# A change to a kernel

A Trainium2 kernel in raw Bass. Each change is traced through the code before it is run; then its result is given, and at the end why.

## The inputs

From the reference program:

~~~python
D_MODEL = 1024
BATCH = 1
SEQ = 256
DEPTH = 2
GRID_W = 64
NA_HEADS = 8
NA_HEAD_DIM = 64
NA_WIDTH = NA_HEADS * NA_HEAD_DIM
NA_WIN_R = 8
NA_WIN_C = 16
DA_HEADS = 4
DA_HEAD_DIM = 64
DA_V_DIM = 2 * DA_HEAD_DIM
DA_WIDTH = DA_HEADS * DA_V_DIM
MIX_WIDTH = NA_WIDTH + DA_WIDTH
IN_COLS = 4 * NA_WIDTH + 4 * DA_WIDTH
Q_BLOCK = 128
T5_BUCKETS = 32
T5_MAX_EXACT = 8
T5_MAX_DIST = 128
NORM_EPS = 1e-6
SUBLN_EPS = 1e-5
N_MEM = 256
N_MIXERS = 3
HEAD_DIM = 64
MIX_HEADS = 12
MIX_WIDTH_2 = MIX_HEADS * HEAD_DIM
XA_HEADS = 4
XA_WIDTH = XA_HEADS * HEAD_DIM
OUT_IN = MIX_WIDTH_2 + XA_WIDTH
ROPE_THETA = 500000.0
ROT_DIM = HEAD_DIM // 4
LN_EPS = 1e-5
RMS_EPS = 1e-6
DEEPNORM_ALPHA = (2.0 * DEPTH) ** 0.25
DEEPNORM_BETA = (8.0 * DEPTH) ** -0.25
NSA_KV_HEADS = 4
NSA_GROUP = MIX_HEADS // NSA_KV_HEADS
NSA_KV_WIDTH = NSA_KV_HEADS * HEAD_DIM
CMP_LEN = 32
CMP_STRIDE = 16
CMP_HIDDEN = 128
SEL_BLOCK = 64
SEL_TOPK = 16
WINDOW = 512
NSA_QBLOCK = 32
MLA_Q_RANK = 256
MLA_V = 64
def setup_inputs(seed=0):
    out = dict(first_inputs(seed))
    for name, value in second_inputs(seed + 1).items():
        if name != "x":
            out[name + "_2"] = value
    return out
def setup_inputs(seed=0):
    import zlib
    import numpy as np
    out = dict(_drawn_inputs(seed))
    spreads = {}
    factors = {'norm_g': 3.612,
     'na_rpb': 4.175,
     'subln_g': 8.0,
     'final_g': 4.54,
     'nsa_cmp_pe_2': 5.167,
     'mla_q_norm_2': 8.0,
     'mla_kv_norm_2': 8.0,
     'moe_b_grp_2': 7.693,
     'moe_b_exp_2': 6.194}
    for name, (base, spread) in spreads.items():
        noise = np.random.default_rng([zlib.crc32(name.encode()), seed]).standard_normal(out[name].shape)
        drawn = base * np.exp(spread * noise) if base else spread * noise
        out[name] = __import__('jax').numpy.asarray(drawn.astype(out[name].dtype))
    for name, factor in factors.items():
        out[name] = (out[name] * factor).astype(out[name].dtype)
    return out
~~~

## The kernel

This version passes the check below. Parts that the changes do not touch are left out, as marked.

~~~python
import math
from contextlib import ExitStack
import concourse.bass as bass
# ... lines 4 to 9 stand in the diff
AX = mybir.AxisListType
P = 128
S = 256
D = 1024
NC = D // P
NEG = -1.0e30
LOW = -3.0e38
# ... lines 17 to 22 stand in the diff
NBLK = -(-S // CAP)
def I(fn, *args, **kw):
    return lambda: fn(*args, **kw)
class Queue:
    def __init__(self, sem):
        self.sem = sem
# ... lines 29 to 31 left out
    def wait(self, *toks):
        for tok in toks:
            for sem, value in tok:
                if self.known.get(id(sem), 0) < value:
                    self.known[id(sem)] = value
                    self.todo.append(lambda e, sem=sem, value=value: e.wait_ge(sem, value))
    def run(self, fn, *toks):
        self.wait(*toks)
        self.n += 1
        sem = self.sem
        self.todo.append(lambda e: fn().then_inc(sem, 1))
        return [(sem, self.n)]
    def quiet(self, fn, *toks):
        self.wait(*toks)
        self.todo.append(lambda e: fn())
    def dma(self, dst, src, sem, *toks):
        self.wait(*toks)
        self.todo.append(lambda e: e.dma_start(dst, src).then_inc(sem, 16))
    def flag(self, ap, most, *toks):
        box = []
        self.wait(*toks)
        self.todo.append(lambda e: box.append(e.value_load(ap, min_val=0, max_val=most)))
# ... lines 54 to 57 left out
    def end(self, limit):
        if self.n:
            self.wait([(self.sem, self.n)])
# ... lines 61 to 63 left out
        def branch(e):
            with e.If(box[0] > limit):
                for fn in body:
                    fn(e)
        self.todo.append(branch)
        if self.n:
            self.wait([(self.sem, self.n)])
        self.n += 1
        sem = self.sem
        self.todo.append(lambda e: e.sem_inc(sem, 1))
        return [(sem, self.n)]
    def emit(self, eng):
        for fn in self.todo:
            fn(eng)
class Buf:
    def __init__(self, mem):
        self.ap = mem[tuple(slice(None) for _ in mem.shape)]
        self.free = []
# ... lines 82 to 85 left out
    def get(self):
        b = self.bufs[self.i % len(self.bufs)]
        self.i += 1
        return b
def build_program(nc, T, out):
    with ExitStack() as ctx:
        def sb(name, shape, dt=F32):
            return ctx.enter_context(nc.sbuf_tensor(name, shape, dt))
        def sem(name):
            return ctx.enter_context(nc.semaphore(name))
# ... lines 96 to 107 stand in the diff
        mkT = sb("mkT", [P, 2, 2, S])
        mv = sb("mv", [P, 2, 2, S])
        gb = sb("gb", [P, 2, D])
        small = sb("small", [P, 1024])
        st = sb("st", [P, 1536])
        ident = sb("ident", [P, P])
        caus = sb("caus", [P, S])
# ... lines 115 to 121 stand in the diff
            cols[0] += n
            assert cols[0] <= 1536
            return st[:, cols[0] - n:cols[0]]
        scol = [0]
        def keep(n):
            scol[0] += n
            assert scol[0] <= 1024, scol
            return small[:, scol[0] - n:scol[0]]
        nload = [0]
        def load(pairs, *toks, q=None):
            s = sem(f"s_l{nload[0]}")
            nload[0] += 1
            for dst, src in pairs:
# ... lines 135 to 146 stand in the diff
                w_unit(src, c0, n, k * i, k)
        def by_cols(src, c0, n):
            for i in range(0, n, 256):
                w_unit(src, c0 + i, min(256, n - i))
        def kv_unit(h2):
            def f(slot):
                v = slot[:, :].rearrange("p (c k j d) -> p c k j d", c=NC, k=2, j=2)
# ... lines 154 to 165 stand in the diff
                by_rows(T["w_in"][l], 2048 * a + 1024, 512)
# ... lines 167 to 176 stand in the diff
                kv_unit(0)
                kv_unit(1)
                by_rows(w, 1280, 512)
# ... lines 180 to 195 stand in the diff
                    by_cols(T["moe_w_up_2"][l, e], 0, 512)
                if e:
# ... lines 198 to 220 stand in the diff
                fn = I(nc.tensor.matmul, out_ap, l, r, start=(i == 0), stop=(i == len(pairs) - 1))
                if i == len(pairs) - 1:
                    return pe.run(fn)
                pe.quiet(fn)
        def flip(out_ap, in_ap):
            k = in_ap.shape[0]
            return I(nc.tensor.transpose, out_ap, in_ap, ident[0:k, 0:k])
        turn = [0]
        def evac(out_ap, in_ap, *toks, scale=None, eng=None):
            turn[0] += 1
            if eng is None:
                eng = act if turn[0] % 2 else dve
            if eng is act:
                return act.run(I(nc.scalar.activation, out_ap, in_ap, ACT.Copy, scale=1.0 if scale is None else scale), *toks)
            if scale is None:
                return dve.run(I(nc.vector.tensor_copy, out_ap, in_ap), *toks)
            return dve.run(I(nc.vector.tensor_scalar, out_ap, in_ap, scale, None, ALU.mult), *toks)
        def flip_all(src, dst, nch, *toks, gain=None):
            got = []
            for c2 in range(0, nch, 2):
                n = min(2, nch - c2)
                b = ringT.get()
                pe.wait(b.free, *toks)
                for i in range(n):
                    for t in range(2):
                        fn = flip(b.ap[:, (i * 2 + t) * P:(i * 2 + t + 1) * P], src[:, t, (c2 + i) * P:(c2 + i + 1) * P])
                        if i == n - 1 and t == 1:
                            tok = pe.run(fn)
                        else:
                            pe.quiet(fn)
                if gain is None:
                    b.free = evac(dst[:, c2:c2 + n, :], b.ap[:, 0:n * S].rearrange("p (c s) -> p c s", c=n), tok)
                else:
                    for i in range(n):
                        b.free = dve.run(I(nc.vector.tensor_scalar,
# ... lines 256 to 261 stand in the diff
            return pool.run(I(nc.gpsimd.tensor_tensor, out_ap, out_ap, mhalf[0:out_ap.shape[0], 0:n], ALU.pow), t1, t_const)
        def row_rstd(src_of, n, eps, *toks):
            ssq, rstd = stat(2), stat(2)
            for t in range(2):
                junk = ringSb.get()
                tok = act.run(I(nc.scalar.activation,
                    junk.ap[:, :, :].rearrange("p a b -> p (a b)")[:, 0:n] if n <= 512 else xn.ap[:, t, 0:n],
                    src_of(t), ACT.Square, accum_out=ssq[:, t:t + 1]), junk.free, xn.free, *toks)
# ... lines 270 to 276 left out
        ng = keep(16)
        nag = keep(128)
        inv = keep(24)
        lamc = keep(2)
        t_x = load([(x[:, :, :], T["x"][0].rearrange("(t p) d -> p t d", p=P))], q=sp)
# ... lines 282 to 289 stand in the diff
                      for i, n in enumerate(names)])
        sub = gb[:, 0, 0:256]
        t_sub = load([(sub, T["subln_g"].rearrange("l d -> (l d)").partition_broadcast(P))])
        t5 = keep(4)
        oneh = ringSb.bufs[0]
        t_t5 = load([(t5[0:32, :], T["t5_table"]), (oneh.ap[0:32, :, :].rearrange("p a b -> p (a b)"), T["c_onehot"])])
        lam, t1 = [], []
        t_lams = []
        for l in range(DEPTH):
            li = 0.8 - 0.6 * math.exp(-0.3 * l)
            d2, e2, lm = stat(2), stat(2), stat(1)
            for i in range(2):
# ... lines 302 to 304 left out
                t1 = dve.run(I(nc.vector.tensor_tensor_reduce,
                    junk, lamv[:, 256 * i + 64 * l:256 * i + 64 * l + 64],
                    lamv[:, 256 * i + 128 + 64 * l:256 * i + 192 + 64 * l], 1.0, 0.0, ALU.mult, ALU.add,
                    d2[:, i:i + 1]), t_lam, t1)
            t1 = act.run(I(nc.scalar.activation, e2, d2, ACT.Exp), t1)
            t1 = dve.run(I(nc.vector.tensor_scalar, lm, e2[:, 0:1], e2[:, 1:2], li, ALU.subtract, ALU.add), t1)
            lam.append(lm)
            t_lams.append(t1)
            t_sub = pool.run(I(nc.gpsimd.tensor_scalar,
                sub[:, 128 * l:128 * l + 128], sub[:, 128 * l:128 * l + 128], 1.0 - li, None, ALU.mult), t_sub)
        def attention(jobs):
            def scores(j):
                j["E"], j["sum"], j["tE"] = [], [], []
                for q, k in j["parts"]:
                    b = ringA.get()
                    bs = b.ap.rearrange("p (t k) -> p t k", t=2)
                    pe.wait(b.free, *j["toks"])
                    for t in range(2):
                        n = P if j["causal"] and t == 0 else S
                        fn = I(nc.tensor.matmul, bs[:, t, 0:n], q(t), k[:, 0:n], start=True, stop=True)
                        tok = pe.run(fn) if t else pe.quiet(fn)
                    mx, nm, sm = stat2("mx"), stat2("nm"), stat2("sm")
                    if j["bias"]:
                        z = ringSb.get()
                        src = z.ap
# ... lines 330 to 335 left out
                    else:
                        z = b
                        src = bs
                        tok2 = dve.run(I(nc.vector.tensor_reduce, mx.ap, bs, AX.X, ALU.max), tok, mx.free)
                    tok3 = dve.run(I(nc.vector.tensor_scalar, nm.ap, mx.ap, -j["scale"], None, ALU.mult), tok2, nm.free)
                    mx.free = tok3
                    E = ringE.get()
# ... lines 343 to 352 left out
            def turned(j):
                E = j["E"][0]
# ... lines 355 to 378 left out
                pe.wait(b.free, tE)
                todo = [(0, 0), (0, 1), (1, 1)] if j["causal"] else [(0, 0), (0, 1), (1, 0), (1, 1)]
                for i, (kc, t) in enumerate(todo):
                    fn = flip(b.ap[:, (kc * 2 + t) * P:(kc * 2 + t + 1) * P], E.ap[:, t, kc * P:(kc + 1) * P])
                    tok = pe.run(fn) if i == len(todo) - 1 else pe.quiet(fn)
# ... lines 384 to 386 left out
                if j["causal"]:
                    tok = evac(pf[:, 0:S], b.ap[:, 0:S], tok, PT.free, eng=act)
                    tok = evac(pf[:, S + P:2 * S], b.ap[:, S + P:2 * S], tok, PT.free, eng=act)
# ... lines 390 to 393 left out
            def values(j):
                b = ringO.get()
                PT, dv = j["PT"], j["dv"]
                pe.wait(b.free, j["tPT"])
                for t in range(2):
                    kcs = [0] if j["causal"] and t == 0 else [0, 1]
                    tok = group([(PT.ap[:, kc, t * P:(t + 1) * P], j["v"](kc)) for kc in kcs], b.ap[:, t * dv:(t + 1) * dv])
# ... lines 401 to 410 left out
        pairs = {}
        def stat2(name):
            if name not in pairs:
                pairs[name] = Ring([Buf(stat(2)) for _ in range(4)])
            return pairs[name].get()
# ... lines 416 to 445 stand in the diff
                tk = evac(dst(t), ps, tok)
                got.extend(tk)
# ... lines 448 to 456 stand in the diff
        for l in range(DEPTH):
# ... lines 458 to 465 stand in the diff
                for h in range(4):
                    b = ringA.get()
                    t1 = group([(t5[0:32, h:h + 1].broadcast_to([32, P]), oneh.ap[0:32, :, :].rearrange("p a b -> p (a b)"))], b.ap, b.free, t_t5)
                    b.free = evac(u5[:, 512 * h:512 * h + 512], b.ap, t1)
                    t_u5 = t_u5 + b.free
                oneh.free = t1
                scr = nc.dram_tensor("t5_scratch", (P, 2048), F32, kind="Internal").ap()
                t_y = load([(scr, u5)], t_u5, q=pool)
                t_v5 = load([(v5[:, :, :], bass.AP(scr.tensor, 127, [[2047, P], [512, 4], [1, 384]]))], t_y, q=pool)
                rscr = nc.dram_tensor("rpb_scratch", (64, 2 * 8 * 7 * 128), F32, kind="Internal").ap()
# ... lines 476 to 479 left out
                                [[2 * 8 * 7 * 128 - 1, 64], [128, 6], [1, 64]]))
                        for r in range(2) for h in range(8)], t_nat, t_rp, q=pool)
            for h in range(8):
                t_bias = pool.run(I(nc.gpsimd.tensor_tensor,
                    bias[:, h], bias[:, h], nam.unsqueeze(1).broadcast_to([P, 6, 64]), ALU.add), t_b, t_const)
# ... lines 485 to 505 stand in the diff
                    gv, gv, sub[:, 128 * l:128 * l + 128].unsqueeze(1).broadcast_to([P, 4, 128]), ALU.mult), t_gate, t_sub)
            jobs = []
            t_out = []
            for h in range(8):
                def finish(ps, r, tok, h=h):
                    for t in range(2):
                        c = slice(64 * h, 64 * h + 64)
                        tk = dve.run(I(nc.vector.scalar_tensor_tensor,
                            out=y[:, t, c], in0=ps[:, t, :], scalar=r.ap[:, t:t + 1], in1=sg[:, t, c],
                            op0=ALU.mult, op1=ALU.mult), tok, t_pr, t_y)
                    r.free = tk
                    t_out.extend(tk)
                    return tk
                o, c = 64 * (h % 2), h // 2
                jobs.append(dict(
                    parts=[(lambda t, o=o, c=c: qk[o:o + 64, c, t * P:(t + 1) * P], qk[o:o + 64, 4 + c, :])],
                    bias=lambda t, h=h: bias[:, h, 2 - 2 * t:6 - 2 * t, :].rearrange("p m k -> p (m k)"),
                    causal=False, scale=1.0, lam=None, v=lambda kc, h=h: vv[:, kc, 64 * h:64 * h + 64], dv=64,
                    toks=[t_pr, t_bias], finish=finish))
            for h in range(4):
                def finish(ps, r, tok, h=h):
                    ssq, rstd = stat2("ssq"), stat2("rstd")
                    junk = ringSb.get()
                    for t in range(2):
                        tk = act.run(I(nc.scalar.activation, junk.ap[:, t, 0:128], ps[:, t, :], ACT.Square,
# ... lines 531 to 534 left out
                    c = slice(512 + 128 * h, 640 + 128 * h)
                    for t in range(2):
                        tk2 = dve.run(I(nc.vector.scalar_tensor_tensor,
                            out=y[:, t, c], in0=ps[:, t, :], scalar=rstd.ap[:, t:t + 1], in1=sg[:, t, c],
# ... lines 539 to 542 left out
                jobs.append(dict(
                    parts=[(lambda t, s=s, h=h: qk[64 * s:64 * s + 64, 8 + h, t * P:(t + 1) * P],
# ... lines 545 to 550 left out
            def add(t, half, ps, tok):
                c = slice(512 * half, 512 * half + 512)
                tk = dve.run(I(nc.vector.tensor_tensor, x[:, t, c], ps, x[:, t, c], ALU.add), tok)
                t_new.extend(tk)
                return tk
            t_new = []
            project_out(t_out, add)
            t_x = t_new
            t_y = hT.free
        rstd, tok = row_rstd(lambda t: x[:, t, :], D, 1e-6, t_x)
        t_g = load([(gb[:, 0, :], T["final_g"].partition_broadcast(P))], t_out)
        for t in range(2):
            t_x = dve.run(I(nc.vector.scalar_tensor_tensor,
                out=x[:, t, :], in0=x[:, t, :], scalar=rstd[:, t:t + 1], in1=gb[:, 0, :], op0=ALU.mult, op1=ALU.mult), tok, t_g)
        gb_free = t_x
        xn.free = tok
# ... lines 567 to 570 left out
        for l in range(DEPTH):
            g, _ = cols_T(256, memT, mkT[:, l], None, t_mT)
            got = []
# ... lines 574 to 578 left out
        t1 = load([(pos_i[:, :], T["posT"])])
        t1 = dve.run(I(nc.vector.tensor_copy, posf, pos_i[:, :]), t1)
# ... lines 581 to 598 left out
        t_trig = act.run(I(nc.scalar.activation, trig, ang, ACT.Sin), t2)
# ... lines 600 to 613 left out
        def layer_norm(i, j, t_z, z):
# ... lines 615 to 617 left out
            for t in range(2):
                bs = stat(12)
# ... lines 620 to 623 left out
            got = []
            for t in range(2):
                tk = dve.run(I(nc.vector.tensor_scalar, z[:, t, :], z[:, t, :], mv2[:, 2 * t:2 * t + 1], rstd[:, t:t + 1],
                                                           ALU.subtract, ALU.mult), tok)
                tk = dve.run(I(nc.vector.tensor_tensor, z[:, t, :], z[:, t, :], gb[:, 0, :], ALU.mult), tk, t_gl)
                got = got + dve.run(I(nc.vector.tensor_tensor, x[:, t, :], z[:, t, :], gb[:, 1, :], ALU.add), tk)
            gb_free_box[0] = got
            return got
        gb_free_box = [gb_free]
        def cross_jobs(l, q_of, t_q, t_ok, t_out):
            jobs = []
            for h in range(4):
                def finish(ps, r, tok, h=h):
                    for t in range(2):
                        c = slice(768 + 64 * h, 832 + 64 * h)
                        tk = dve.run(I(nc.vector.tensor_scalar, y[:, t, c], ps[:, t, :], r.ap[:, t:t + 1], None, ALU.mult), tok, t_ok)
                    r.free = tk
                    t_out.extend(tk)
                    return tk
                o, c = 64 * (h % 2), h // 2
                jobs.append(dict(parts=[(lambda t, o=o, c=c: q_of[o:o + 64, c, t * P:(t + 1) * P], mkT[o:o + 64, l, c, :])],
                                 bias=None, causal=False, scale=1.0, lam=None, v=lambda kc, h=h: mv[:, l, kc, 64 * h:64 * h + 64],
                                 dv=64, toks=[t_q, t_mem], finish=finish))
            return jobs
        def cbias(t):
            return caus[:, P:S] if t == 0 else caus[:, :]
        def moe(l, t_x):
            tail = v5[:, :, :].rearrange("p h m -> p (h m)")[:, 512:1536]
            rw = tail[:, 0:160].rearrange("p (c n) -> p c n", n=20)
            rb = tail[:, 160:180]
            below, ones, iota = tail[:, 192:320], tail[:, 320:448], tail[:, 448:448 + CAP]
            t_rw = load([(rw[:, :, 0:4], T["moe_w_grp_2"][l].rearrange("(c p) n -> p c n", p=P)),
                         (rw[:, :, 4:20], T["moe_w_exp_2"][l].rearrange("(c p) n -> p c n", p=P)),
# ... lines 657 to 662 stand in the diff
                tok = group([(hT.ap[:, c, t * P:(t + 1) * P], rw[:, c, :]) for c in range(NC)], b.ap[:, 20 * t:20 * t + 20], b.free, t_rw, t_T)
            t_logit = tok
            W = tail[:, 576:1024]
            used = [0]
            def tmp(*dims):
# ... lines 668 to 675 left out
            chain = [tok + t_rw + t_const]
            def v(fn):
                chain[0] = dve.run(fn, chain[0])
            lg = tmp(2, 20)
            v(I(nc.vector.tensor_tensor, lg, b.ap[:, 0:40].rearrange("p (t n) -> p t n", t=2),
                                        rb.unsqueeze(1).broadcast_to([P, 2, 20]), ALU.add))
# ... lines 682 to 686 left out
            def softmax4(src):
                m, ee, s, r, p = tmp(2), tmp(2, 4), tmp(2), tmp(2), tmp(2, 4)
                v(I(nc.vector.tensor_reduce, m, src, AX.X, ALU.max))
                v(I(nc.vector.tensor_tensor, ee, src, m.unsqueeze(2).broadcast_to([P, 2, 4]), ALU.subtract))
                chain[0] = act.run(I(nc.scalar.activation, ee, ee, ACT.Exp), chain[0])
                v(I(nc.vector.tensor_reduce, s, ee, AX.X, ALU.add))
# ... lines 693 to 726 left out
            pe.wait(b.free, chain[0])
# ... lines 728 to 742 left out
            G = qf[:, 2 * GS + 1024:6 * GS + 1024].rearrange("p (e n) -> p e n", e=4)
# ... lines 744 to 747 left out
            def block(blk, get, put, t_free, t_z):
# ... lines 749 to 780 left out
                def up(i):
                    g, e = i // 4, i % 4
                    xs = slice(CAP * g, CAP * g + CAP)
                    def product(bank):
                        for f2 in range(0, 4, 2):
                            u, w, tw = get(2 * P)
# ... lines 787 to 804 left out
                def down(i):
                    g, e = i // 4, i % 4
                    hh, hhf, t_h = state[i]
                    if e == 0:
                        pe.wait(byr[0].free, byr[1].free)
                    for f2 in range(0, 4, 2):
                        ud, wd, td = get(1024, 2)
                        pe.wait(t_h, td)
                        for half in range(2):
                            for f in range(2):
                                fn = I(nc.tensor.matmul, byr[half].ap[0:CAP, :], hhf[:, CAP * (f2 + f):CAP * (f2 + f) + CAP],
# ... lines 816 to 820 left out
                    if e == 3:
                        yg = yg2[g % 2]
                        for half in range(2):
                            t_y = act.run(I(nc.scalar.activation, yg[:, 512 * half:512 * half + 512], byr[half].ap[0:CAP, :], ACT.Copy),
# ... lines 825 to 827 left out
                def scatter(g):
                    yg = yg2[g % 2]
                    got = []
                    for t in range(2):
                        for half in range(2):
# ... lines 833 to 840 left out
                            got = got + b.free
# ... lines 842 to 854 left out
            before = [b.free for b in bufs]
# ... lines 856 to 870 left out
            def get(n, chunks=NC):
                k = state["n"]
                state["n"] += 1
                w = rooms[k % 2].rearrange("p (c n) -> p c n", n=n)
                sp.dma(w, order[k % len(order)], s_rooms[k % 2], state["free"][k % 2])
                return k, w, [(s_rooms[k % 2], 16 * (k // 2 + 1))]
# ... lines 877 to 883 left out
            for b, f in zip(bufs, before):
                b.free = f + t_past
            t_z = t_z + t_past
            hT.free = t_z
            t_nat_box[0] = t_tail[0] = t_z
            return layer_norm(l, 1, t_z, z)
        t_tail = [t_out]
        count_i = ctx.enter_context(nc.sbuf_tensor("count_i", [P, 1], I32))
        t_nat_box = [t_nat]
        def residual(l, t_out):
            t_z = []
            def add(t, half, ps, tok):
                c = slice(512 * half, 512 * half + 512)
                tk = dve.run(I(nc.vector.scalar_tensor_tensor, out=xn.ap[:, t, c], in0=x[:, t, c], scalar=ALPHA, in1=ps,
                                                              op0=ALU.mult, op1=ALU.add), tok, xn.free)
                t_z.extend(tk)
# ... lines 900 to 906 stand in the diff
        dve.wait(t_nat)
        for G in range(2):
            def use(t, ps, tok, G=G):
                dst = QN[:, t, 384 * G:384 * G + 384].rearrange("p (i g d) -> p g i d", i=3, g=2)
# ... lines 911 to 923 stand in the diff
                tk = evac(QN[:, t, 768 + 256 * k:1024 + 256 * k], ps[:, 0:256], tok, eng=act)
                t_n.extend(tk)
# ... lines 926 to 941 stand in the diff
        w1 = [weights(P, 16) for _ in range(2)]
        hid = sg[:, 0, 800:960]
        w2 = sg[:, 0, 400:528].rearrange("p (j d) -> p j d", j=2)
        t_w2 = load([(w2, T["nsa_cmp_w2_2"][0].rearrange("j n d -> n j d"))], t_trig)
        hb = stat(2)
        t_hid = []
        for j in range(2):
            b = ringA.get()
            tok = group([(w1[i // 16][1][64 * j:64 * j + 64, i % 16, :],
                          kc[64 * j:64 * j + 64, :, i:i + 241:16]) for i in range(32)], b.ap[:, 0:80], b.free,
                        w1[0][2], w1[1][2], t_pe)
            t1 = act.run(I(nc.scalar.activation, hb[:, j:j + 1], b.ap[:, 64:65], ACT.Copy), tok)
            b.free = act.run(I(nc.scalar.activation,
                hid[:, 80 * j:80 * j + 64], b.ap[:, 0:64], ACT.Silu, bias=hb[:, j:j + 1]), t1, t_trig)
            t_hid = t_hid + b.free
        for u, _, _ in w1:
            done(u, tok)
# ... lines 959 to 961 left out
        for h in range(4):
            tok = group([(hidv[:, 0, h, 0:15], w2[:, 0, :])], b.ap[0:15, 64 * h:64 * h + 64], b.free, t_hid, t_w2)
        b.free = t1 = evac(kcn[0:15, :], b.ap[0:15, 0:256], tok, t_trig, eng=act)
        t1 = rope(kcn[0:15, :].rearrange("p (t h d) -> p t h d", t=1, h=4), 4, 8, 0, sg[:, 1, 512:1024], slice(2, 3), 15, t1)
        kcT = sg[:, 1, 160:192].rearrange("p (c n) -> p c n", c=2)
        b = ringT.get()
        for c in range(2):
            tok = pe.run(flip(b.ap[:, 16 * c:16 * c + 15], kcn[0:15, 128 * c:128 * c + 128]), b.free, t1)
        b.free = t_kcT = evac(kcT[:, :, 0:15], b.ap[:, 0:32].rearrange("p (c n) -> p c n", c=2)[:, :, 0:15], tok, eng=act)
        vb = xn.ap[:, 0, 0:768].rearrange("p (c n) -> p c n", c=3)
        t_vb = pool.run(I(nc.gpsimd.memset, vb, 0.0), xn.free)
# ... lines 973 to 984 left out
        b1.free = b2.free = t_v
# ... lines 986 to 995 left out
        toks = []
# ... lines 997 to 1026 left out
        for c in range(3):
# ... lines 1028 to 1032 left out
            b.free = tok = evac(pcT, b.ap[:, 0:S], tok, pt.free)
            b = ringO.get()
            for t in range(2):
                tok2 = group([(pcT[:, t * P:(t + 1) * P], vb[:, c, :])], b.ap[:, t * S:(t + 1) * S], b.free, tok, t_v)
            pt.free = tok2
            b.free = evac(y[:, :, 256 * c:256 * c + 256], b.ap.rearrange("p (t n) -> p t n", t=2), tok2, hT.free, t_y)
            t_c = t_c + b.free
        t_oc = t_c
        xn.free = t_EC + tok2
        jobs = []
        t_out2 = []
        last = {}
        for h in range(12):
            for k in range(2):
                def finish(ps, r, tok, h=h, k=k):
                    c = slice(64 * h, 64 * h + 64)
                    for t in range(2):
                        tk = dve.run(I(nc.vector.tensor_scalar, r.ap[:, t:t + 1], r.ap[:, t:t + 1], gates[:, t, 3 * h + 1 + k:3 * h + 2 + k], None, ALU.mult), tok)
                    for t in range(2):
                        tk = dve.run(I(nc.vector.scalar_tensor_tensor,
                            out=y[:, t, c], in0=ps[:, t, :], scalar=r.ap[:, t:t + 1], in1=y[:, t, c], op0=ALU.mult, op1=ALU.add),
                            tk, t_oc, last.get(h, []))
                    r.free = tk
                    last[h] = tk
                    t_out2.extend(tk)
                    return tk
                g = h // 3
                jobs.append(dict(parts=[(qT(h), qk[64 * (g % 2):64 * (g % 2) + 64, 6 + 2 * k + g // 2, :])], bias=cbias, causal=True,
                                 scale=1.0, lam=None, v=lambda kc, k=k, g=g: vv[:, kc, 256 * k + 64 * g:256 * k + 64 * g + 64], dv=64,
                                 toks=[t_qT, t_n], finish=finish))
        jobs += cross_jobs(0, xqT, t_xq, t_y, t_out2)
        attention(jobs)
# ... lines 1065 to 1079 stand in the diff
        rk, tok2 = row_rstd(lambda t: cn[:, t, 256:384], 128, 1e-6, got)
        for t in range(2):
            dve.run(I(nc.vector.tensor_scalar, cn[:, t, 0:256], cn[:, t, 0:256], rq[:, t:t + 1], None, ALU.mult), tok1)
            t1 = dve.run(I(nc.vector.tensor_scalar, cn[:, t, 256:384], cn[:, t, 256:384], rk[:, t:t + 1], None, ALU.mult), tok2)
        cT = sg[:, 1, 192:960].rearrange("p (c s) -> p c s", c=3)
        t_cT = flip_all(cn, cT, 3, t1, t_qg, gain=qg)
        kr = xn.ap[:, :, 0:96]
        t1 = pool.run(I(nc.gpsimd.memset, kr[:, :, 0:64], 0.0), xn.free)
        t1 = t1 + act.run(I(nc.scalar.activation, kr[:, :, 64:96], cn[:, :, 384:416], ACT.Copy), got, xn.free)
        t1 = rope(kr[:, :, 64:96].rearrange("p t (h d) -> p t h d", h=1), 1, 16, 8, xn.ap[:, 0, 128:1024], slice(0, 2), P, t1)
        b = ringT.get()
        for t in range(2):
            tok = pe.run(flip(b.ap[0:96, t * P:(t + 1) * P], kr[:, t, :]), b.free, t1)
        krT = xn.ap[:, 1, 256:512]
        b.free = t_kr = evac(krT[64:96, :], b.ap[64:96, 0:S], tok, eng=act)
        QM = nat[:, 0:2304].rearrange("p (t n) -> p t n", t=2)
        t_qn = []
        for i in range(2):
            u, wq, tw = weights(576, 2)
            for k in range(2):
                c0 = 288 * k
                for t in range(2):
                    b = ringA.get()
                    tok = group([(cT[:, c, t * P:(t + 1) * P], wq[:, c, c0:c0 + 288]) for c in range(2)], b.ap[:, 0:288], b.free, tw, t_cT)
                    b.free = evac(QM[:, t, 576 * i + c0:576 * i + c0 + 288], b.ap[:, 0:288], tok, t_nat_box[0])
                    t_qn.extend(b.free)
            done(u, tok)
        u, wk, tw = weights(P, 12)
        def KT(h, p0, p1, n=1):
            m = hT.ap[p0:p1, h:h + n, :] if h < 8 else qk[p0:p1, 4 + h:4 + h + n, :]
            return m if n > 1 else m.rearrange("p a s -> p (a s)")
        t_k = []
        for h2 in range(0, 12, 2):
# ... lines 1113 to 1126 left out
        t1 = rope(QM.rearrange("p t (h d) -> p t h d", d=96)[:, :, :, 64:96], 12, 16, 8, gb.rearrange("p a b -> p (a b)"), slice(0, 2), P, t_qn, gb_free_box[0])
        gb_free_box[0] = t1
        t_q = []
        for h2 in range(0, 12, 2):
# ... lines 1131 to 1136 left out
        xn.free = t_k
        jobs = []
        t_out3 = []
        for h in range(12):
# ... lines 1141 to 1147 left out
            jobs.append(dict(parts=[(lambda t, h=h: qk[0:96, h, t * P:(t + 1) * P], KT(h, 0, 96))], bias=cbias, causal=True,
                             scale=1.0 / math.sqrt(96.0), lam=None, v=lambda kc, h=h: vv[:, kc, 64 * h:64 * h + 64], dv=64,
# ... lines 1150 to 1152 left out
        hT.free = t_out3
        t_nat_box[0] = t_q
        t_x = residual(1, t_out3)
        t_x = moe(1, t_x)
        s_out = sem("s_out")
        sp.dma(out[0].rearrange("(t p) d -> p t d", p=P), x[:, :, :], s_out, t_x)
        sp.wait([(s_out, 16)])
# ... lines 1160 to 1179 left out
def shape_constants():
# ... lines 1181 to 1185 left out
    lo = np.clip(col - 8, 0, 48)[:, None]
# ... lines 1187 to 1189 left out
    tok = (np.arange(2)[None, :] * P + np.arange(P)[:, None])[:, :, None]
# ... lines 1191 to 1230 left out
~~~

## The check

Each version is built for the chip and then run in the instruction-level simulator with its race detector on. The run must end, and the outputs must be finite and agree with the reference within bounds. A version can fail by a data race, a semaphore race, a deadlock, NaN or inf, wrong values, a read of memory that it has not written, or a refusal by the build. The simulator fills memory that was never written with NaN and refuses most reads of bytes that still belong to an earlier tile.

## Change 1, to the kernel above

~~~diff
--- before.py
+++ after.py
@@ -4,6 +4,7 @@
 import numpy as np
 from concourse import mybir
 F32 = mybir.dt.float32
+F32R = mybir.dt.float32r
 I32 = mybir.dt.int32
 ALU = mybir.AluOpType
 ACT = mybir.ActivationFunctionType
@@ -17,6 +18,7 @@
 DEPTH = 2
 ALPHA = (2.0 * DEPTH) ** 0.25
 NSLOT = 10
+NLAND = 6
 MASK_COLS = 64
 E_N = 16
 CAP = 96
@@ -96,12 +98,16 @@
         pe, dve, act, pool, sp = (Queue(sem("s_" + n)) for n in ("pe", "dve", "act", "pool", "sp"))
         banks = [Buf(ctx.enter_context(nc.psum_tensor(f"ps{i}", [P, 512], F32))) for i in range(8)]
         ringA, ringT, ringO = Ring(banks[0:4]), Ring(banks[4:6]), Ring(banks[6:8])
+        shared = [("hT", [P, NC, S]), ("xn", [P, 2, D]), ("vy", [P, 4, D])] + \
+                 [(f"w{i}", [P, 2048]) for i in range(NLAND, NSLOT)]
+        with ExitStack() as first:
+            halves = {n: first.enter_context(nc.sbuf_tensor(n + "_r", shape, F32R)) for n, shape in shared}
+        plain = {n: sb(n, shape) for n, shape in shared}
+        hT, xn, vy = Buf(plain["hT"]), Buf(plain["xn"]), plain["vy"]
+        hT_r, xn_r, vy_r = halves["hT"], halves["xn"], halves["vy"]
+        vv, y, y_r = vy[:, 0:2, :], vy[:, 2:4, :], vy_r[:, 2:4, :]
         x = sb("x", [P, 2, D])
-        hT = Buf(sb("hT", [P, NC, S]))
-        xn = Buf(sb("xn", [P, 2, D]))
         qk = sb("qk", [P, 16, S])
-        vy = sb("vy", [P, 4, D])
-        vv, y = vy[:, 0:2, :], vy[:, 2:4, :]
         sg = sb("sg", [P, 2, D])
         nat = sb("nat", [P, 3072])
         v5 = sb("v5", [P, 4, 384])
@@ -115,7 +121,8 @@
         ringSb = Ring([Buf(sb(f"sb{i}", [P, 2, S])) for i in range(3)])
         ringE = Ring([Buf(sb(f"e{i}", [P, 2, S])) for i in range(4)])
         ringP = Ring([Buf(sb(f"p{i}", [P, 2, S])) for i in range(2)])
-        slots = [sb(f"w{i}", [P, 2048]) for i in range(NSLOT)]
+        slots = [sb(f"w{i}", [P, 2048]) for i in range(NLAND)] + [plain[f"w{i}"] for i in range(NLAND, NSLOT)]
+        split_w = [halves[f"w{i}"] for i in range(NLAND, NSLOT)]
         slot_sem = [sem(f"s_w{i}") for i in range(NSLOT)]
         cols = [0]
         def stat(n):
@@ -135,12 +142,13 @@
                 (q or act).dma(dst, src, s, *toks)
             return [(s, 16 * len(pairs))]
         units = []
+        kind = ["split"]
         def w_unit(src, c0, n, k0=0, k=None):
             k = k or src.shape[0] // P
             def f(slot):
                 return [(slot[:, 0:k * n].rearrange("p (c n) -> p c n", n=n),
                          src.rearrange("(c p) n -> p c n", p=P)[:, k0:k0 + k, c0:c0 + n])]
-            units.append(f)
+            units.append((f, kind[0], k * n))
         def by_rows(src, c0, n):
             k = src.shape[0] // P // 2
             for i in range(2):
@@ -154,12 +162,12 @@
                 return [(v[:, :, k, j, :], T["nsa_w_in_2"][0].rearrange("(c p) n -> p c n", p=P)
                          [:, :, 768 + 256 * j + 128 * h2 + 64 * k:832 + 256 * j + 128 * h2 + 64 * k])
                         for j in range(2) for k in range(2)]
-            units.append(f)
+            units.append((f, kind[0], 2048))
         def cmp_unit(i):
             def f(slot):
                 return [(slot[64 * j:64 * j + 64, :].rearrange("p (l n) -> p l n", l=16),
                          T["nsa_cmp_w1_2"][0, j].rearrange("(l d) n -> d l n", d=64)[:, 16 * i:16 * i + 16]) for j in range(2)]
-            units.append(f)
+            units.append((f, kind[0], 2048))
         for l in range(DEPTH):
             for a in range(2):
                 by_cols(T["w_in"][l], 2048 * a, 1024)
@@ -167,10 +175,12 @@
                 by_rows(T["w_in"][l], 2048 * a + 1536, 512)
             for u in range(2):
                 by_rows(T["w_out"][l], 512 * u, 512)
+        kind[0] = "plain"
         for l in range(DEPTH):
             by_cols(T["mem_w_kv_2"][l], 0, 512)
         for l in range(DEPTH):
             if l == 0:
+                kind[0] = "split"
                 w = T["nsa_w_in_2"][0]
                 by_rows(w, 0, 384)
                 by_rows(w, 384, 384)
@@ -180,16 +190,21 @@
                 by_rows(w, 1792, 512)
                 w_unit(w, 2304, 36)
                 w_unit(w, 2340, 256)
+                kind[0] = "plain"
                 cmp_unit(0)
                 cmp_unit(1)
             else:
+                kind[0] = "split"
                 by_rows(T["mla_w_in_2"][0], 0, 416)
                 w_unit(T["mla_w_in_2"][0], 416, 256)
+                kind[0] = "plain"
                 w_unit(T["mla_w_uq_2"][0], 0, 576)
                 w_unit(T["mla_w_uq_2"][0], 576, 576)
                 w_unit(T["mla_w_ukv_2"][0], 0, 1536)
+            kind[0] = "split"
             for u in range(2):
                 by_rows(T["w_out_2"][l], 512 * u, 512)
+            kind[0] = "wide"
             for e in range(E_N + 1):
                 if e < E_N:
                     by_cols(T["moe_w_gate_2"][l, e], 0, 512)
@@ -198,23 +213,55 @@
                     by_rows(T["moe_w_down_2"][l, e - 1], 0, 1024)
         landed = [0] * NSLOT
         ready = {}
+        at = {}
+        fetched = [0]
         taken = [0]
-        def fetch(u, toks):
-            if u < len(units):
-                k = u % NSLOT
-                for dst, src in units[u](slots[k]):
+        pair_free = [[], []]
+        def fetch(k, toks):
+            u = fetched[0]
+            if u < len(units) and (k < NLAND or units[u][1] == "wide"):
+                fetched[0] += 1
+                for dst, src in units[u][0](slots[k]):
                     sp.dma(dst, src, slot_sem[k], toks)
                     landed[k] += 16
                 ready[u] = [(slot_sem[k], landed[k])]
+                at[u] = k
+            elif k >= NLAND:
+                pair_free[(k - NLAND) // 2] = pair_free[(k - NLAND) // 2] + toks
+        def widen():
+            before = [pair_free[0], pair_free[1]]
+            pair_free[0] = pair_free[1] = []
+            for k in range(NLAND, NSLOT):
+                fetch(k, before[(k - NLAND) // 2])
         def weights(n=None, chunks=NC):
             u = taken[0]
             taken[0] += 1
-            w = slots[u % NSLOT]
+            w = slots[at[u]]
             if n:
                 w = w[:, 0:chunks * n].rearrange("p (c n) -> p c n", n=n)
             return u, w, ready[u]
         def done(u, toks):
-            fetch(u + NSLOT, toks)
+            fetch(at[u], toks)
+        parted = {}
+        def split_unit(u):
+            if u < len(units) and units[u][1] == "split" and u not in parted:
+                i = len(parted) % 2
+                hi, lo = split_w[2 * i], split_w[2 * i + 1]
+                n = units[u][2]
+                w = slots[at[u]]
+                tok = act.run(I(nc.scalar.activation, hi[:, 0:n], w[:, 0:n], ACT.Copy), ready[u], pair_free[i])
+                tok = dve.run(I(nc.vector.tensor_tensor, lo[:, 0:n], w[:, 0:n], hi[:, 0:n].bitcast(F32), ALU.subtract), tok)
+                pair_free[i] = []
+                done(u, tok)
+                parted[u] = (i, hi, lo, tok)
+        def split_weights(n, chunks=NC):
+            u = taken[0]
+            taken[0] += 1
+            split_unit(u)
+            split_unit(u + 1)
+            i, hi, lo, tok = parted[u]
+            hi, lo = (w[:, 0:chunks * n].rearrange("p (c n) -> p c n", n=n) for w in (hi, lo))
+            return i, hi, lo, tok
         def group(pairs, out_ap, *toks):
             pe.wait(*toks)
             for i, (l, r) in enumerate(pairs):
@@ -256,6 +303,37 @@
                             dst[:, c2 + i, :], b.ap[:, i * S:(i + 1) * S], gain[:, c2 + i:c2 + i + 1], None, ALU.mult), tok)
                 got = got + b.free
             return got
+        def flip_split(src, lo, *toks, gain=None):
+            got = []
+            lo4 = lo.rearrange("p t (c s) -> p c t s", s=P)
+            for c2 in range(0, NC, 2):
+                b = ringT.get()
+                pe.wait(b.free, *toks)
+                for i in range(2):
+                    for t in range(2):
+                        fn = flip(b.ap[:, (i * 2 + t) * P:(i * 2 + t + 1) * P], src[:, t, (c2 + i) * P:(c2 + i + 1) * P])
+                        tok = pe.run(fn) if i + t == 2 else pe.quiet(fn)
+                if gain is None:
+                    tok = act.run(I(nc.scalar.activation, hT_r[:, c2:c2 + 2, :], b.ap.rearrange("p (c s) -> p c s", c=2), ACT.Copy), tok)
+                    b.free = dve.run(I(nc.vector.tensor_tensor, lo4[:, c2:c2 + 2], b.ap.rearrange("p (c t s) -> p c t s", c=2, t=2),
+                                       hT_r[:, c2:c2 + 2, :].bitcast(F32).rearrange("p c (t s) -> p c t s", t=2), ALU.subtract), tok)
+                else:
+                    for i in range(2):
+                        c, ps = c2 + i, b.ap[:, i * S:(i + 1) * S]
+                        tk = act.run(I(nc.scalar.activation, hT_r[:, c, :], ps, ACT.Copy, scale=gain[:, c:c + 1]), tok)
+                    for i in range(2):
+                        c, ps = c2 + i, b.ap[:, i * S:(i + 1) * S]
+                        b.free = dve.run(I(nc.vector.scalar_tensor_tensor, out=lo4[:, c], in0=ps.rearrange("p (t s) -> p t s", t=2),
+                                           scalar=gain[:, c:c + 1], in1=hT_r[:, c, :].bitcast(F32).rearrange("p (t s) -> p t s", t=2),
+                                           op0=ALU.mult, op1=ALU.subtract), tk)
+                got = got + b.free
+            return got
+        def halves_of(lo):
+            def hi_part(c, t=None):
+                return hT_r[:, c, :] if t is None else hT_r[:, c, t * P:(t + 1) * P]
+            def lo_part(c, t=None):
+                return lo[:, :, c * P:(c + 1) * P] if t is None else lo[:, t, c * P:(c + 1) * P]
+            return hi_part, lo_part
         def rsqrt(out_ap, in_ap, mul, eps, *toks):
             n = in_ap.shape[1]
             t1 = pool.run(I(nc.gpsimd.tensor_scalar, out_ap, in_ap, mul, eps, ALU.mult, ALU.add), *toks)
@@ -282,8 +360,8 @@
         t_const = t_mh + load([(ident[:, :], T["c_ident"]), (caus[:, :], T["c_caus"]), (nam, T["c_na"]),
                                (cmadd, T["c_cmadd"]), (cmone, T["c_cmone"]), (inv, T["c_inv"]),
                                (ng, T["norm_gT"])])
-        for u in range(NSLOT):
-            fetch(u, [])
+        for k in range(NLAND):
+            fetch(k, [])
         lamv = keep(512)
         names = ("lambda_q1", "lambda_k1", "lambda_q2", "lambda_k2")
         t_lam = load([(lamv[:, 128 * i:128 * i + 128], T[n].rearrange("l d -> (l d)").partition_broadcast(P))
@@ -416,30 +494,50 @@
         def cols_T(n, rhs, dst, scale, *toks):
             got = []
             for c2 in range(0, n // P, 2):
-                u, w, tw = weights(S)
                 b = ringA.get()
-                for i in range(2):
-                    tok = group([(w[:, c, i * P:(i + 1) * P], rhs[:, c, :]) for c in range(NC)],
-                                b.ap[:, i * S:(i + 1) * S], b.free, tw, *toks)
-                done(u, tok)
+                if isinstance(rhs, tuple):
+                    j, hi, lo, tw = split_weights(S)
+                    for i in range(2):
+                        m = slice(i * P, (i + 1) * P)
+                        tok = group([p for c in range(NC) for p in
+                                     ((hi[:, c, m], rhs[0](c)), (hi[:, c, m], rhs[1](c)), (lo[:, c, m], rhs[0](c)))],
+                                    b.ap[:, i * S:(i + 1) * S], b.free, tw, *toks)
+                    pair_free[j] = tok
+                else:
+                    u, w, tw = weights(S)
+                    for i in range(2):
+                        tok = group([(w[:, c, i * P:(i + 1) * P], rhs[:, c, :]) for c in range(NC)],
+                                    b.ap[:, i * S:(i + 1) * S], b.free, tw, *toks)
+                    done(u, tok)
                 b.free = evac(dst[:, c2:c2 + 2, :], b.ap.rearrange("p (c s) -> p c s", c=2), tok, scale=scale)
                 got = got + b.free
             return got, tok
         def rows(n, lhs, use, *toks, parts=2):
             bs = [ringA.get(), ringA.get()]
             nch = NC // parts
+            split = isinstance(lhs, tuple)
             for i in range(parts):
-                u, w, tw = weights(n, nch)
+                if split:
+                    j, hi, lo, tw = split_weights(n, nch)
+                else:
+                    u, w, tw = weights(n, nch)
                 for t in range(2):
                     pe.wait(bs[t].free, tw, *toks)
-                    for k in range(nch):
-                        c = nch * i + k
-                        fn = I(nc.tensor.matmul, bs[t].ap[:, 0:n], lhs[:, c, t * P:(t + 1) * P], w[:, k, :],
-                               start=(c == 0), stop=(c == NC - 1))
-                        tok = pe.run(fn) if k == nch - 1 else pe.quiet(fn)
+                    if split:
+                        ops = [p for k in range(nch) for c in (nch * i + k,) for p in
+                               ((lhs[0](c, t), hi[:, k, :]), (lhs[0](c, t), lo[:, k, :]), (lhs[1](c, t), hi[:, k, :]))]
+                    else:
+                        ops = [(lhs[:, nch * i + k, t * P:(t + 1) * P], w[:, k, :]) for k in range(nch)]
+                    for k, (l, r) in enumerate(ops):
+                        last = k == len(ops) - 1
+                        fn = I(nc.tensor.matmul, bs[t].ap[:, 0:n], l, r, start=(i == 0 and k == 0), stop=(i == parts - 1 and last))
+                        tok = pe.run(fn) if last else pe.quiet(fn)
                     if i == parts - 1:
                         bs[t].free = use(t, bs[t].ap[:, 0:n], tok)
-                done(u, tok)
+                if split:
+                    pair_free[j] = tok
+                else:
+                    done(u, tok)
             return tok
         def copy_rows(dst, got):
             def use(t, ps, tok):
@@ -448,9 +546,10 @@
                 return tk
             return use
         def project_out(t_y, add):
-            t_T = flip_all(y, hT.ap, NC, t_y, hT.free)
+            act.wait(hT.free)
+            t_T = flip_split(y, y_r, t_y)
             for half in range(2):
-                tok = rows(512, hT.ap, lambda t, ps, tok, half=half: add(t, half, ps, tok), t_T)
+                tok = rows(512, halves_of(y_r), lambda t, ps, tok, half=half: add(t, half, ps, tok), t_T)
             hT.free = tok
         t_nat = t_vv = t_sg = []
         t_qk = []
@@ -458,8 +557,9 @@
             rstd, tok = row_rstd(lambda t: x[:, t, :], D, 1e-6, t_x)
             for t in range(2):
                 t1 = dve.run(I(nc.vector.tensor_scalar, xn.ap[:, t, :], x[:, t, :], rstd[:, t:t + 1], None, ALU.mult), tok, t_x)
-            t_h = flip_all(xn.ap, hT.ap, NC, t1, hT.free, t_const, gain=ng[:, 8 * l:8 * l + 8])
-            xn.free = t_h
+            act.wait(hT.free, t_const)
+            t_h = flip_split(xn.ap, xn_r, t1, t_const, gain=ng[:, 8 * l:8 * l + 8])
+            h2 = halves_of(xn_r)
             if l == 0:
                 u5 = y[:, :, :].rearrange("p a b -> p (a b)")
                 t_u5 = []
@@ -485,21 +585,21 @@
             t_pr = []
             for a in range(2):
                 for i in range(2):
-                    g, tok = cols_T(512, hT.ap, qk[:, 8 * a + 4 * i:8 * a + 4 * i + 4, :], 0.125 if i == 0 else None, t_h, t_qk)
+                    g, tok = cols_T(512, h2, qk[:, 8 * a + 4 * i:8 * a + 4 * i + 4, :], 0.125 if i == 0 else None, t_h, t_qk)
                     t_pr = t_pr + g
                 got = []
                 act.wait(t_vv)
                 dve.wait(t_vv)
-                rows(512, hT.ap, copy_rows(lambda t: vv[:, t, 512 * a:512 * a + 512], got), t_h)
+                rows(512, h2, copy_rows(lambda t: vv[:, t, 512 * a:512 * a + 512], got), t_h)
                 t_pr = t_pr + got
                 t_gate = []
                 def silu(t, ps, tok, a=a):
                     tk = act.run(I(nc.scalar.activation, sg[:, t, 512 * a:512 * a + 512], ps, ACT.Silu), tok, t_sg)
                     t_gate.extend(tk)
                     return tk
-                tok = rows(512, hT.ap, silu, t_h)
+                tok = rows(512, h2, silu, t_h)
                 t_pr = t_pr + t_gate
-            hT.free = tok
+            hT.free = xn.free = tok
             for t in range(2):
                 gv = sg[:, t, 512:1024].rearrange("p (h d) -> p h d", h=4)
                 t_G = pool.run(I(nc.gpsimd.tensor_tensor,
@@ -657,6 +757,7 @@
                          (rb[:, 0:4], T["moe_b_grp_2"][l].partition_broadcast(P)),
                          (rb[:, 4:20], T["moe_b_exp_2"][l].partition_broadcast(P)),
                          (below, T["c_below"]), (ones, T["c_ones"]), (iota, T["c_iota"])], t_tail[0])
+            widen()
             t_T = flip_all(x, hT.ap, NC, t_x, hT.free)
             b = ringT.get()
             for t in range(2):
@@ -900,7 +1001,10 @@
                 return tk
             project_out(t_out, add)
             return layer_norm(l, 0, t_z, xn.ap)
-        t_T = flip_all(x, hT.ap, NC, t_x, hT.free)
+        act.wait(hT.free)
+        dve.wait(xn.free)
+        t_T = flip_split(x, xn_r, t_x)
+        h2 = halves_of(xn_r)
         QN = nat[:, 0:2560].rearrange("p (t n) -> p t n", t=2)
         t_n = []
         act.wait(t_nat)
@@ -911,13 +1015,13 @@
                 tk = evac(dst, ps.rearrange("p (g i d) -> p g i d", g=2, i=3), tok, scale=0.125)
                 t_n.extend(tk)
                 return tk
-            rows(384, hT.ap, use, t_T)
+            rows(384, h2, use, t_T)
         kc = qk[:, 10:16, :].rearrange("p a b -> p (a b)")[:, 0:5 * 272].rearrange("p (h s) -> p h s", h=5)
         t_kc = pool.run(I(nc.gpsimd.memset, kc, 0.0), t_out)
         t_pe = load([(kc[64 * j:64 * j + 64, 4, 0:32], T["cmp_peT"][j]) for j in range(2)], t_kc)
         act.wait(t_kc)
         dve.wait(t_kc)
-        g, tok = cols_T(512, hT.ap, kc[:, 0:4, 0:S], None, t_T)
+        g, tok = cols_T(512, h2, kc[:, 0:4, 0:S], None, t_T)
         t_pe = t_pe + g
         for k in range(2):
             def use(t, ps, tok, k=k):
@@ -926,16 +1030,16 @@
                 tk = evac(vv[:, t, 256 * k:256 * k + 256], ps[:, 256:512], tok, tk, eng=act)
                 t_n.extend(tk)
                 return tk
-            rows(512, hT.ap, use, t_T)
+            rows(512, h2, use, t_T)
         gates = sg[:, 0, 700:772].rearrange("p (t n) -> p t n", t=2)
         def use(t, ps, tok):
             tk = act.run(I(nc.scalar.activation, gates[:, t, :], ps, ACT.Sigmoid), tok, t_trig)
             t_n.extend(tk)
             return tk
-        rows(36, hT.ap, use, t_T, parts=1)
+        rows(36, h2, use, t_T, parts=1)
         xqT = v5[:, :, :].rearrange("p h m -> p (h m)")[:, 0:512].rearrange("p (c s) -> p c s", c=2)
-        t_xq, tok = cols_T(256, hT.ap, xqT, 0.125, t_T, t_out)
-        hT.free = tok
+        t_xq, tok = cols_T(256, h2, xqT, 0.125, t_T, t_out)
+        hT.free = xn.free = tok
         t1 = rope(QN.rearrange("p t (h d) -> p t h d", d=64), 20, 8, 0, xn.ap.rearrange("p a b -> p (a b)"), slice(0, 2), P, t_n, xn.free)
         t_qT = flip_all(QN, qk[:, 0:10, :], 10, t1, t_out)
         xn.free = t_qT
@@ -1065,15 +1169,18 @@
         t_nat_box[0] = t_qT
         t_x = residual(0, t_out2)
         t_x = moe(0, t_x)
-        t_T = flip_all(x, hT.ap, NC, t_x, hT.free)
+        act.wait(hT.free)
+        dve.wait(xn.free)
+        t_T = flip_split(x, xn_r, t_x)
+        h2 = halves_of(xn_r)
         cn = sg[:, 0, 160:160 + 832].rearrange("p (t n) -> p t n", t=2)
         t_n = []
         act.wait(t_out2)
         dve.wait(t_out2)
         got = []
-        rows(416, hT.ap, copy_rows(lambda t: cn[:, t, :], got), t_T, t_trig)
-        t_xq, tok = cols_T(256, hT.ap, xqT, 0.125, t_T, t_out2)
-        hT.free = tok
+        rows(416, h2, copy_rows(lambda t: cn[:, t, :], got), t_T, t_trig)
+        t_xq, tok = cols_T(256, h2, xqT, 0.125, t_T, t_out2)
+        hT.free = xn.free = tok
         qg = keep(3)
         t_qg = load([(qg, T["mla_gT"])])
         rq, tok1 = row_rstd(lambda t: cn[:, t, 0:256], 256, 1e-6, got)
~~~

### Trace

1. The hunks in order.
 - Constants `F32R` and `NLAND = 6`.
 - Allocation: `_r` F32R tensors for hT, xn, vy and w6..w9 are opened and closed in `first`, then F32 tensors of the same shapes in the same order.
 - `slots` and `split_w`: w0..w5, with w6..w9 also as two hi/lo pairs.
 - `units` become tuples `(f, kind, n)`, tagged split, plain or wide.
 - `fetch`, `widen`, `weights`, `done`, `split_unit`, `split_weights`: slot_sem and `pair_free`.
 - `flip_split`, `halves_of`: banks 4 and 5, hT_r and a lo tensor.
 - Initial fetch of 6 slots.
 - `cols_T`, `rows`: three products per weight.
 - `project_out`, the layer loop, `moe`, and the NSA and MLA heads use them.

2. Space and aliasing. `first` allocates 2048+2048+4096+4·2048 columns before any other SBUF tensor, and all are released at the end of the `with`. The plain set repeats the shapes in the same order, so an allocator that reuses released space gives equal addresses, and the total does not grow. hT, xn, vy and w6..w9 merely move earlier. Names differ (`hT_r` against `hT`), and w0..w5 do not collide with w6..w9.

3. Who writes the F32R bytes before a matmul reads them? hT_r is written by `act.run(... hT_r ..., ACT.Copy)`. The lo half is written by DVE into xn_r or y_r. hi and lo weights are written in `split_unit` by ACT and DVE. Every F32R matmul operand thus has an F32R writer under its own name, and both operands of each product are F32R. DVE reads hi through `.bitcast(F32)`. No byte is read before its write.

4. Fetch order. Initially units 0..5 go to slots 0..5 and `fetched` is 6. The first `cols_T` calls `split_unit(0)`: pair 0 is w6,w7; `done(0)` puts unit 6 in slot 0. `split_unit(1)`: pair 1; unit 7 goes to slot 1. Second trip: unit 1 is already parted, and `split_unit(2)` takes pair 0, whose `pair_free[0]` was set to the matmul token of unit 0 at the end of trip one. ACT waits on it before overwriting hi, and DVE overwrites lo only after the ACT token. Each completed unit fetches one more, so `at[u+1]` always exists. Extent `n` is exact: 36 columns give 288, 416 give 4·416 = 1664, and the KV unit's four DMAs cover 8·2·2·64 = 2048.

5. Can the boundary with the MoE lose a unit? After `project_out` the next unit is wide, so `split_unit(u+1)` does nothing. Slots 0..5 hold six wide units, and `widen` puts the next four in slots 6..9, waiting on `pair_free` 0 for 6,7 and 1 for 8,9, which are the last matmul tokens of each pair. The shared empty list in `pair_free[0] = pair_free[1] = []` is only rebound, never mutated. At the end of layer 0's 96 wide units, slots 6..9 find a non-wide unit and append their tokens to `pair_free`; slots 0..5 fetch the six following units. The next `split_unit` waits on those tokens. The slot count stays consistent.

6. Semaphores and deadlock. `ready[u]` is the cumulative `landed[k]`. A refetch of slot k waits for the DVE token of lo, which follows the ACT token, which follows ACT's wait on that slot. Hence an increment cannot meet an older wait. In the wide phase it waits for the matmul token. All waits name earlier-traced instructions and every queue keeps trace order, so no cycle forms on SP.

7. In-place lo. `flip_split(xn.ap, xn_r, ...)` writes chunk c of xn while later chunks are still to be transposed. The token is taken at `i + t == 2`, that is i=1,t=1, the last of four transposes; lo writes only chunks c2 and c2+1. The later transposes read other columns. The y case is identical.

8. Does a bank see ACT and DVE together? The Trainium skill's PSUM page makes same bank and quadrant access by two engines an error. Without gain: ACT, then DVE on its token. With gain: both ACT copies come first, `tk` is the second's token and DVE waits for it; the ACT queue is strict FIFO per the same page. `b.free` is the last DVE token. That closes it.

9. Lifetimes. xn_r is now read until the last projection matmul; `hT.free = xn.free = tok` covers it. The next `row_rstd` junk write waits on `xn.free`, rope is passed `xn.free`, and the kr memset and copy wait on it. In MLA, lo overwrites the z of the former layer norm: `t_x` holds its DVE tokens, PE waits on `t_x`, ACT on PE, DVE on ACT. y_r is read until the end of `project_out`; `t_y = hT.free` covers the loop, and in `residual` every later x depends on `add`, which follows all those matmuls. At NSA entry, earlier PE reads and ACT writes of xn are ordered by the Pool token in `xn.free` and by the ACT token that DVE takes, which follows the PE token.

10. Shapes. `lo[:, :, c*P:(c+1)*P]` is [128,2,128] against a [128,256] output; the compression product already has a [64,5,16] moving operand into 80 columns. The subtract's output has three free dims (2,2,128), within the 3-D patterns the Trainium skill gives for the two-tensor form. Only one input is PSUM. ACT takes `scale=gain[:, c:c+1]`, a per-partition pointer, which the ScalarE page allows.

11. Arithmetic. hi·hi + hi·lo + lo·hi is accumulated with one start and one stop per bank; with `parts=2`, start is only at i=0,k=0 and stop only at the last of i=1. The dropped lo·lo term is second-order. In the gain branch DVE computes ps·gain − hi, matching ACT. The `h2` name is reused by later loops only after its last use.

12. The MoE's own `rooms` and `order` lines are left out, so any use of `units` there is unsettled; nothing printed conflicts. The riskiest new access is the in-place lo write over xn or y, closed by the four-transpose token and the chunk-local columns. The forecast is that the version passes, the aliased F32R allocation and the unseen lines being the remaining doubt.

Verdict before the run: it passes the check (chance of passing: 77 in 100).

### Result

The version passed the check.

## Why change 1 passed

A near version failed with a data race:

~~~text
PsumBankConflict: PSUM bank conflict (core 0): DVE READ(ps4) and the earlier Activation READ(ps4) both use PSUM bank 4, partitions 0-31, and nothing orders them: the earlier instruction is Activation instruction #20 and engine DVE is only synchronized with Activation instructions through #19.
Prior Instruction I-15431 : ACT Activation out=[dt.float32r@hT_r_set+256:[[2048, 128], [1, 256]]] in=[dt.float32@ps4_set+256:[[512, 128], [1, 256]], 0, dt.float32@small_set+153:[[1024, 128], [1, 1]], 0] func=ActivationFunctionType.Copy  update:S[s_act]++1
[cut]
~~~

From that version to this one:

~~~diff
--- before.py
+++ after.py
@@ -322,4 +322,6 @@
                         c, ps = c2 + i, b.ap[:, i * S:(i + 1) * S]
                         tk = act.run(I(nc.scalar.activation, hT_r[:, c, :], ps, ACT.Copy, scale=gain[:, c:c + 1]), tok)
+                    for i in range(2):
+                        c, ps = c2 + i, b.ap[:, i * S:(i + 1) * S]
                         b.free = dve.run(I(nc.vector.scalar_tensor_tensor, out=lo4[:, c], in0=ps.rearrange("p (t s) -> p t s", t=2),
                                            scalar=gain[:, c:c + 1], in1=hT_r[:, c, :].bitcast(F32).rearrange("p (t s) -> p t s", t=2),
~~~

It could most easily have broken in the gain branch of `flip_split`. Both halves of one PSUM bank are read there by ACT (`ps, ACT.Copy, scale=gain[:, c:c + 1]`) and again by DVE (`in0=ps.rearrange(...)`).

In the near version both instructions stood in one `for i` loop. DVE's read for i=0 waited only for ACT's first copy (#19), while ACT's second copy (#20), which reads `ps4_set+256` and writes `hT_r_set+256`, was already free to run. The message names this pair as two reads of bank 4, "synchronized with Activation instructions through #19".

This version ends the first loop and opens a second. Both ACT copies are queued first, `tk` is left as the second copy's token, and both DVE instructions wait for it. ACT's queue is strict FIFO, so that token covers both copies. PE reuses the bank only after `b.free`, the last DVE token.

The deciding rule is that two engines may not use one PSUM bank and quadrant at once, reads against reads and disjoint columns included. The PSUM skill page states it, and the message reports one such pair of reads on bank 4, partitions 0-31. The branch without gain makes one ACT copy and one DVE subtract per bank, chained by `tok`.

The trace in hindsight. Step 8 decided it: "both ACT copies come first, `tk` is the second's token and DVE waits for it", which is the line pair that the near version lacked. Step 11 is false on one point: "one start and one stop per bank" holds in `rows`, but `cols_T` calls `group` twice per bank, so that bank gets two starts and two stops. This does no harm, because the first group has issued its last matmul before the second start, which clears bits and not data. The recounts agree: 16·4 + 16·2 = 96 wide units per layer, 4·416 = 1664, and transposes ending at i + t = 2. Step 12 leaves `rooms` and `order` open because those lines are not printed; step 9's z of the former layer norm also rests partly on left-out lines of `moe`, where `z` is set. The pass settles these doubts, and that of the aliased F32R allocation in step 2, only for the build and for the paths that the simulator ran; a chip run is not run.

To carry over. When one PSUM bank's halves are each read by ACT and then by DVE, check that the first DVE read waits for the last ACT read of the whole bank, or that ACT's later read waits for that DVE read; a wait merely for the copy of its own columns is not enough.
